# A change to a kernel

A Trainium2 kernel in raw Bass. Each change is traced through the code before it is run; then its result is given, and at the end why.

## The inputs

From the reference program:

~~~python
D_MODEL = 1024
BATCH = 1
SEQ = 256
DEPTH = 2
N_NSA_HEADS = 8
N_NSA_KV = 2
NSA_GROUP = N_NSA_HEADS // N_NSA_KV
N_SB_HEADS = 4
N_FOX_HEADS = 4
HEAD_DIM = D_MODEL // (N_NSA_HEADS + N_SB_HEADS + N_FOX_HEADS)
MIX_WIDTH = (N_NSA_HEADS + N_SB_HEADS + N_FOX_HEADS) * HEAD_DIM
ROPE_DIM = HEAD_DIM // 4
ROPE_THETA = 500000.0
CMP_BLOCK = 32
CMP_STRIDE = 16
CMP_HIDDEN = HEAD_DIM
SEL_BLOCK = 64
SEL_TOPK = 16
WINDOW = 512
Q_BLOCK = 128
SEL_Q_BLOCK = 32
MEM_LEN = 256
N_MEM_HEADS = 4
MEM_HEAD_DIM = 64
D_FF = 2816
CONV_WIDTH = 3
EPS = 1e-6
NSA_Q = N_NSA_HEADS * HEAD_DIM
NSA_KV = N_NSA_KV * HEAD_DIM
NSA_GATES = 3 * N_NSA_HEADS
SB_W = N_SB_HEADS * HEAD_DIM
FOX_W = N_FOX_HEADS * HEAD_DIM
IN_COLS = NSA_Q + 6 * NSA_KV + NSA_GATES + 3 * SB_W + 3 * FOX_W + N_FOX_HEADS
GRID_W = 64
CTX_LEN = 256
N_MIXERS = 2
RET_HEADS = 4
RET_QK_DIM = D_MODEL // RET_HEADS
RET_V_DIM = 2 * D_MODEL // RET_HEADS
RET_CHUNK = 128
DECAY_EXP_FWD = 5.0
DECAY_EXP_BWD = 5.5
def setup_inputs(seed=0):
    out = dict(first_inputs(seed))
    for name, value in second_inputs(seed + 1).items():
        if name != "x":
            out[name + "_2"] = value
    return out
def setup_inputs(seed=0):
    import zlib
    import numpy as np
    out = dict(_drawn_inputs(seed))
    spreads = {}
    factors = {'norm_mix': 3.144,
     'b_forget': 3.522,
     'cmp_pe_k': 8.0,
     'norm_cross': 8.0,
     'norm_mem': 8.0,
     'conv_b': 4.748,
     'norm_mix_2': 3.9,
     'norm_ffn_2': 6.535,
     'final_norm_2': 2.715}
    for name, (base, spread) in spreads.items():
        noise = np.random.default_rng([zlib.crc32(name.encode()), seed]).standard_normal(out[name].shape)
        drawn = base * np.exp(spread * noise) if base else spread * noise
        out[name] = __import__('jax').numpy.asarray(drawn.astype(out[name].dtype))
    for name, factor in factors.items():
        out[name] = (out[name] * factor).astype(out[name].dtype)
    return out
~~~

## The kernel

This version passes the check below. Parts that the changes do not touch are left out, as marked.

~~~python
import numpy as np
from contextlib import ExitStack
import concourse.bass as bass
from concourse import mybir
S = 256
D = 1024
KB = D // 128
DEPTH = 2
DH = 64
D_FF = 2816
FB = D_FF // 128
NC_BLK = 16
N_CMP = 15
CMP_L = 32
# ... lines 15 to 17 left out
PIECE = 1024
RING = 8
# ... lines 20 to 33 left out
def stage_table():
    table, r, p, j = [], 0, 0, 0
    for name, i, n, ada in STAGES:
        steps = n // 2
# ... lines 38 to 45 left out
TABLE, N_STREAM = stage_table()
# ... lines 47 to 58 left out
V_MIX = _take(2 * KB)
# ... lines 60 to 65 left out
V_PE = _take(DEPTH * 2 * CMP_L)
# ... lines 67 to 72 left out
NV = _v[0]
# ... lines 74 to 137 left out
        self.eng, self.sem, self.n, self.i, self.per = eng, sem, 0, None, 0
# ... lines 139 to 149 left out
def transformer(nc, xT_d, memT_d, ctxT_d, cond_d, stream_d, vecs_d, const_d, rope1_d, rope2_d, decay_d,
# ... lines 151 to 154 left out
    with ctx:
        def sb(name, shape, dt=F32):
            return ctx.enter_context(nc.sbuf_tensor(name, shape, dt))
        def sem(name):
            return ctx.enter_context(nc.semaphore(name))
# ... lines 160 to 162 left out
        WX = sb("WX", [128, PIECE], F32R)
# ... lines 164 to 166 left out
        AH, AL = AHs[:, :, :, 0:S], ALs[:, :, :, 0:S]
# ... lines 168 to 173 left out
        vecs = sb("vecs", [128, NV])
# ... lines 175 to 179 left out
        gw = sb("gw", [128, KB, 32])
        gwg = sb("gwg", [128, KB, 32])
# ... lines 182 to 197 left out
        cvs = sb("cv", [128, 2, S + 2])
        cv = cvs[:, :, 0:S]
# ... lines 200 to 208 left out
        def at(name, shape, kb, dt=F32):
            return nc.alloc_sbuf_tensor_at(name, shape, dt, offset=arena_at + kb * 1024)
        P = at("P", [128, 22, S], 0)
# ... lines 212 to 215 left out
        rows_k = at("rows_k", [128, CMP_L, 2 * NC_BLK], 44)
        PT = at("PT", [128, 2, 2, 512], 28)
        rope1 = at("rope1", [128, 2, S], 56)
        VCb = at("VCb", [128, 4, 128], 58)
        mq = at("mq", [128, 2, S], 60)
        sT = mq
# ... lines 222 to 228 stand in the diff
        FH = at("FH", [128, FB, S], 0, F32R)
        FL = at("FL", [128, FB, S], 22, F32R)
        Q2 = at("Q2", [128, 8, S], 0)
        G2 = at("G2", [128, 16, S], 8)
        K2 = at("K2", [128, 8, 2 * S], 24)
        W2 = at("W2", [128, RET_HEADS, 4, S], 24)
# ... lines 235 to 238 left out
        rope2 = at("rope2", [128, 4 * S], 56)
# ... lines 240 to 244 left out
        accs = ctx.enter_context(nc.psum_tensor("accs", [128, 4, 512], F32))
        projs = ctx.enter_context(nc.psum_tensor("projs", [128, 2, 512], F32))
        acc = [accs[:, i, :] for i in range(4)]
        proj = [projs[:, i, :] for i in range(2)]
        ob = [ctx.enter_context(nc.psum_tensor(f"ob{i}", [128, 512], F32)) for i in range(2)]
        misc = ob[1]
# ... lines 251 to 256 stand in the diff
            sem(n) for n in ("in_rope1", "in_rope2", "in_gw", "in_w1v", "in_w1k", "in_w2"))
        in_decay = [sem("in_decay0"), sem("in_decay1")]
        arrived = [sem(f"arrived{r}") for r in range(RING)]
        loaded = sem("loaded")
        consumed = sem("consumed")
        wh_ready = sem("wh_ready")
        mm_done = sem("mm_done")
        bank_free = [sem("bank_free0"), sem("bank_free1")]
        sq_ready, sq_used, rms_ready = sem("sq_ready"), sem("sq_used"), sem("rms_ready")
        t_ready, nh_ready, nl_ready = sem("t_ready"), sem("nh_ready"), sem("nl_ready")
        x_ready = sem("x_ready")
        a_chain, v_chain, p_chain = sem("a_chain"), sem("v_chain"), sem("p_chain")
        setup_a, setup_v, setup_p = sem("setup_a"), sem("setup_v"), sem("setup_p")
        gwg_ready, gate_mm, gates_ready, fa_ready, fl_ready, fw_ready, cc_mm, cc_ready = (
            sem(n) for n in ("gwg_ready", "gate_mm", "gates_ready", "fa_ready", "fl_ready", "fw_ready", "cc_mm", "cc_ready"))
        in_swap, swap_used, cos_done, rope_done = sem("in_swap"), sem("swap_used"), sem("cos_done"), sem("rope_done")
        swap_zero = sem("swap_zero")
        turn_mm, turned = sem("turn_mm"), sem("turned")
        kb_ready, part_mm, part_ready, hid_mm, hid_ready, cmp_mm, kc_ready, vc_ready, zero_ready = (
            sem(n) for n in ("kb_ready", "part_mm", "part_ready", "hid_mm", "hid_ready", "cmp_mm", "kc_ready", "vc_ready", "zero_ready"))
        st_mm, st_ready, cs_mm, cs_ready, ce_ready, pc_ready, pct_mm, pct_ready = (
            sem(n) for n in ("st_mm", "st_ready", "cs_mm", "cs_ready", "ce_ready", "pc_ready", "pct_mm", "pct_ready"))
        sc_ready, max_ready, exp_ready, p_ready, t_mm, pt_ready, pv_done = (
            sem(n) for n in ("sc_ready", "max_ready", "exp_ready", "p_ready", "t_mm", "pt_ready", "pv_done"))
        ln_ready, sp_ready, cut_ready = (sem(n) for n in ("ln_ready", "sp_ready", "cut_ready"))
        oh_ready, ol_ready = sem("oh_ready"), sem("ol_ready")
        tap_ready, silu_ready, prod_ready, fh_ready, fl2_ready = (
            sem(n) for n in ("tap_ready", "silu_ready", "prod_ready", "fh_ready", "fl2_ready"))
        in_cond, mod_ready, ret_sc, ret_w, ret_o, ret_g, ret_sq, ret_ms, ret_rms, ret_t, ret_h, ret_l = (
            sem(n) for n in ("in_cond", "mod_ready", "ret_sc", "ret_w", "ret_o", "ret_g", "ret_sq", "ret_ms", "ret_rms", "ret_t", "ret_h", "ret_l"))
        y_ready, out_done, ret_v = sem("y_ready"), sem("out_done"), sem("ret_v")
        both_ready = sem("both_ready")
        sum_ready, ms_done, gl_ready, gate_sum, conv_ready = (
            sem(n) for n in ("sum_ready", "ms_done", "gl_ready", "gate_sum", "conv_ready"))
        bank_done = sem("bank_done")
        still_ready = sem("still_ready")
# ... lines 293 to 301 left out
        def finish(units):
            for n, u in enumerate(units):
                u["ends"] = n + 1 == len(units) or units[n + 1]["b"] != u["b"]
                u["starts"] = n == 0 or units[n - 1]["b"] != u["b"]
            return units
        def count(units, kind):
            return sum(u["kind"] == kind for u in units)
        def tiles(un):
# ... lines 310 to 315 stand in the diff
            return mod[:, 48 * layer + KB * c:48 * layer + KB * c + KB]
        def is_first(step):
            return type(step) is int and step == 0
        def loop(eng, steps, step, chain=None, per=0, peel=0):
            for i in range(peel):
                step(i, False)
            if steps > 1:
# ... lines 323 to 326 left out
                if chain:
                    chain.leave(steps - 1)
            step(steps - 1, True)
        @block.sync
# ... lines 331 to 342 stand in the diff
                if r >= LAG:
                    sp.wait_ge(arrived[r - LAG], 16)
                    sp.sem_inc(loaded, 1)
            sp.dma_start(rope1[:], rope1_d).then_inc(in_rope1, 16)
            def ask(r, turn, s):
                sp.wait_ge(consumed, r - (RING - 1))
                sp.dma_start(ring[:, s, :], stream_d[r]).then_inc(arrived[s], 16)
                back = (s - LAG) % RING
                sp.wait_ge(arrived[back], turn * 16 + (16 if back < s else 0))
                sp.sem_inc(loaded, 1)
            full = N_STREAM // RING
# ... lines 354 to 358 left out
            for r in range(N_STREAM - LAG, N_STREAM):
                sp.wait_ge(arrived[r % RING], 16 * (r // RING + 1))
                sp.sem_inc(loaded, 1)
            for kb in range(KB):
                sp.wait_ge(y_ready, kb + 1)
                sp.dma_start(out_d[:, kb, :], ybuf[:, kb, :]).then_inc(out_done, 16)
            sp.wait_ge(out_done, 16 * KB)
        @block.scalar
        def _(act):
# ... lines 368 to 370 left out
            def split(r, s):
                act.wait_ge(loaded, r + 1)
                A(WH[:, s, :], ring[:, r % RING, :], ACT.Copy).then_inc(wh_ready, 1)
# ... lines 374 to 376 left out
            def split_both(r):
                act.wait_ge(loaded, r + 1)
                A(WH[:, 0, :], ring[:, r % RING, :], ACT.Copy).then_inc(wh_ready, 2)
            def weights(k, evac=None, per=0, peel=0, before=None, tail=None, after=None, evac_first=False, banks=True, late=None, raw=None):
                st = TABLE[k]
                def step(i, last):
                    if last and raw:
                        split_ahead(TABLE[k + 1]["r0"] + 1)
                        act.wait_ge(mm_done, i * 2 + (st["p0"] + 1))
                        split_both(TABLE[k + 1]["r0"])
                        raw()
                        return
                    if late and is_first(i):
                        late()
                    if late and is_first(i) and not last:
                        for s in range(2):
                            act.wait_ge(mm_done, st["p0"] + s + 1)
                            split(next_piece(st, i, s), s)
                        if evac:
                            evac(0, 0)
                        return
                    for s in range(2):
                        if last and s == 1 and tail:
                            tail()
                        act.wait_ge(mm_done, i * 2 + (st["p0"] + s + 1))
                        if before:
                            before(i, s)
                        if evac and evac_first:
                            evac(i, s)
                        if not last:
                            split(next_piece(st, i, s), s)
                        elif k + 1 < len(TABLE):
                            split(TABLE[k + 1]["r0"] + s, s)
                        if late and evac and s == 0 and type(i) is int and i == 1:
                            evac(0, 1)
                            continue
                        if late and evac and s == 1 and type(i) is int and i == 1:
                            evac(1, 0)
                        if evac and not evac_first:
                            evac(i, s)
# ... lines 417 to 424 left out
            def upper(step, count):
                act.wait_ge(prod_ready, count)
                A(FH[:, step, :], prod[:], ACT.Copy).then_inc(fh_ready, 1)
# ... lines 428 to 496 left out
            def attend(units):
                u0, U = n["u"], len(units)
                def exps(v):
                    u, un = u0 + v, units[v]
                    prob, score = prob_of(u), scores_of(u)
                    if un["kind"] == "stick":
# ... lines 503 to 507 left out
                        A(prob[:, :, 0:384], prob[:, :, 0:384], ACT.Ln, bias=1.0).then_inc(ln_ready, 1)
# ... lines 509 to 516 left out
                    ins.then_inc(exp_ready, 1)
                    n["soft"] += 1
                def turned_copy(v):
                    u, un = u0 + v, units[v]
                    act.wait_ge(t_mm, u + 1)
                    if u >= 2:
                        act.wait_ge(pv_done, u - 1)
                    w = 512 if un["kind"] == "full" else 384
# ... lines 525 to 531 stand in the diff
                    n["o"] += 1
                exps(0)
                for v in range(U):
# ... lines 535 to 537 left out
                    if v and units[v - 1]["ends"]:
                        out_block(v - 1)
                out_block(U - 1)
                n["u"] += U
            act.preload_act_table(ACT.Sqrt)
            for i in range(DEPTH):
# ... lines 544 to 551 stand in the diff
                    for kb in range(4, KB):
                        raw_high(gain, kb, 0)
                    split(0, 0)
                    act.wait_ge(loaded, 2)
                    A(WX[:], ring[:, 1, :], ACT.Copy).then_inc(wh_ready, 1)
                    act.wait_ge(in_ones, 16)
                    raw_squares()
                def memory_kv(step, s):
                    A((mq if step == 0 else mk)[:, s, :], proj[s][:, 0:S], ACT.Copy).then_inc(bank_free[s], 1)
                def turned_out(t, dst, bank):
                    act.wait_ge(turn_mm, 4 * i + t + 1)
                    A(dst, bank.rearrange("p (a n) -> p a n", a=4), ACT.Copy).then_inc(turned, 1)
                def memory_high(*blocks):
                    for kb in blocks:
                        high(n["scaled"], kb, sel=1)
# ... lines 567 to 579 stand in the diff
                    if step == 2:
                        swap(1, 1, 9, 2)
# ... lines 582 to 585 left out
                    if step == 0:
                        act.wait_ge(mm_done, TABLE[k0]["p0"])
                        act.dma_start(gw[:], gw_d[i]).then_inc(in_gw, 16)
# ... lines 589 to 595 left out
                    if step == 3 and i == 0:
                        root()
                        act.dma_start(crow[:], cond_d[0:1, :].to_broadcast([128, PIECE])).then_inc(in_cond, 16)
                        act.dma_start(crow_ctx[:], cond_d[1:2, :].to_broadcast([128, PIECE])).then_inc(in_cond, 16)
# ... lines 600 to 604 left out
                    if step == 5:
# ... lines 606 to 608 left out
                        A(csum[:], accs[:, 0:2, 0:DH], ACT.Copy).then_inc(part_ready, 1)
                        memory_high(0, 1)
                    if step == 6:
# ... lines 612 to 616 left out
                        A(hidk[:], acc[2][0:64, 2 * NC_BLK:4 * NC_BLK].rearrange("p (g n) -> p g n", g=2), ACT.Silu).then_inc(hid_ready, 1)
# ... lines 618 to 666 left out
                def up(step, s):
# ... lines 668 to 681 left out
                    if s == 1:
                        act.wait_ge(conv_ready, step * 2 + (n["conv"] + 1))
                        A(cv[:, 0, :], cv[:, 0, :], ACT.Silu).then_inc(silu_ready, 1)
# ... lines 685 to 694 left out
            def second_ffn(k, layer):
                def swiglu(step, s):
                    if s == 0:
                        if is_first(step):
                            act.preload_act_table(ACT.Silu)
                        act.wait_ge(bank_free[0], step + (n["q"] + 2))
                        A(cv[:, 0, :], cv[:, 0, :], ACT.Silu, bias=cvs[:, 0, S:S + 1]).then_inc(silu_ready, 1)
# ... lines 702 to 710 left out
            def gained_square(kb):
                act.wait_ge(sq_used, 8 * n["norm"] + kb + 5)
                A(scr1[:, kb % 4, :], x[:, kb, :], ACT.Square, scale=vecs[:, V_FINAL1 + kb:V_FINAL1 + kb + 1]).then_inc(sq_ready, 1)
# ... lines 714 to 728 left out
            n["x"] += 8
            def swap(rot, steps):
# ... lines 731 to 739 stand in the diff
                if step in (0, 1):
                    act.wait_ge(in_ctx, 16)
# ... lines 742 to 749 left out
            def gate(i, s):
                A(G2[:, i * 2 + s, :], proj[s][:, 0:S], ACT.Silu).then_inc(bank_free[s], 1)
# ... lines 752 to 755 left out
            def keys(i, s):
                A(K2[:, i * 2 + s, :], proj[s][:], ACT.Copy, scale=256 ** -0.5).then_inc(bank_free[s], 1)
# ... lines 758 to 762 left out
            def ret_root(h):
                act.wait_ge(ret_ms, h + 1)
                A(rms[:], proj[0][:, 0:S], ACT.Sqrt, bias=eps, scale=1.0 / 512).then_inc(ret_rms, 1)
            def ret_high(h):
                act.wait_ge(ret_t, h + 1)
                A(GH[:, 4 * h:4 * h + 4, :], G2[:, 4 * h:4 * h + 4, :], ACT.Copy).then_inc(ret_h, 1)
            def values(i, s):
                h, part = divmod(2 * i + s, 4)
                if part == 3:
                    for t in range(2):
                        A(V2[:, h % 2, t, :], acc[t], ACT.Copy).then_inc(ret_v, 1)
            def heads(i, s):
                h, part = divmod(2 * i + s, 4)
# ... lines 776 to 810 left out
        def _(dve):
# ... lines 812 to 845 left out
            def weights(k, evac=None, per=0, peel=False, before=None, gate=None, into_x=False, after=None, raw=None, ahead=None, late=None):
                st = TABLE[k]
                def part(i, last):
                    def ada(a):
# ... lines 850 to 950 left out
            def low(m, kb, sel=0, shift=None):
                dve.wait_ge(nh_ready, 8 * m + kb + 1)
                hi = AH[:, kb, sel, :].bitcast(F32)
# ... lines 954 to 973 left out
            def attend(units):
# ... lines 975 to 983 left out
                def second(v):
                    u, un = u0 + v, units[v]
                    prob = prob_of(u)
# ... lines 987 to 992 left out
                    dve.wait_ge(exp_ready, n["soft"] + 1)
# ... lines 994 to 1024 left out
            dve.wait_ge(setup_v, 3)
            dve.sem_inc(bank_free[0], 1)
            dve.sem_inc(bank_free[1], 1)
# ... lines 1028 to 1034 stand in the diff
                    split(0, 0, 0)
                    split_ahead(1, 1)
# ... lines 1037 to 1043 stand in the diff
                    dve.wait_ge(cos_done, 4 * i + part + 1)
                    V.tensor_tensor(P[:, b0:b0 + nb, :], P[:, b0:b0 + nb, :], cv[:, 0:nb, :], ALU.add).then_inc(rope_done, 1)
                    dve.wait_ge(rope_done, 4 * i + part + 1)
                def memory_scaled(*blocks):
                    for kb in blocks:
                        scaled(n["split"], memT, gain_m, kb, rstd_m)
                def memory_low(*blocks):
# ... lines 1051 to 1080 stand in the diff
                        V.scalar_tensor_tensor(out=fa[:], in0=fu[:], scalar=-1.0, in1=fu[:], op0=ALU.mult, op1=ALU.max).then_inc(fa_ready, 1)
                        memory_low(0, 1)
                        memory_scaled(4, 5)
# ... lines 1084 to 1098 left out
                    if step == 9:
# ... lines 1100 to 1106 left out
                        V.tensor_tensor(cs[:], cs[:], cmx[:].unsqueeze(3).to_broadcast([128, 2, 8, NC_BLK]), ALU.subtract).then_inc(cs_ready, 1)
                    if step == 10:
# ... lines 1109 to 1113 left out
                        V.tensor_tensor(cs[:], cs[:], cmx[:].unsqueeze(3).to_broadcast([128, 2, 8, NC_BLK]), ALU.mult).then_inc(pc_ready, 1)
                def mixed(step, s):
# ... lines 1116 to 1121 left out
                    ins.then_inc(bank_free[s], 1)
# ... lines 1123 to 1191 left out
            def second_ffn(k, layer):
                def product(step, s):
                    V.tensor_tensor(cvs[:, s, :], bank(step, s)[:, 0:S + 2], rstd1[:], ALU.mult).then_inc(bank_free[s], 1)
                    if s == 1:
                        dve.wait_ge(bank_free[1], step + (n["q"] + 2))
# ... lines 1197 to 1207 left out
                if layer == 0:
                    weights(k + 1, gate=mod_of(layer, 5), into_x=True, raw=(gs[:, 2, :], 0, mod_of(1, 0)), ahead=lambda: modulations(1))
                else:
# ... lines 1211 to 1217 stand in the diff
                dve.wait_ge(cos_done, 4 * DEPTH + rot + 1)
                V.tensor_tensor(what[:, 2 * h:2 * h + 2, 0:S], what[:, 2 * h:2 * h + 2, 0:S], cv[:], ALU.add).then_inc(rope_done, 1)
                dve.wait_ge(rope_done, 4 * DEPTH + rot + 1)
            def context(step):
                if step == 0:
                    dve.wait_ge(in_rope2, 16)
                    for kb in range(KB):
                        V.scalar_tensor_tensor(out=x[:, kb, :], in0=x[:, kb, :], scalar=vecs[:, V_FINAL1 + kb:V_FINAL1 + kb + 1], in1=rstd[:],
# ... lines 1226 to 1234 stand in the diff
                if step in (6, 8):
                    for kb in range(2 * step - 12, 2 * step - 8):
# ... lines 1237 to 1240 left out
            weights(K, after=context)
            weights(K + 1, after=lambda step: context(4 + step))
# ... lines 1243 to 1251 stand in the diff
                dve.wait_ge(ret_sc, h + 1)
                dve.wait_ge(in_decay[h % 2], 16 * (h // 2 + 1))
                for b in range(2):
                    V.tensor_tensor(W2[:, h, 2 * b:2 * b + 2, :].rearrange("p a n -> p (a n)"), proj[b],
# ... lines 1256 to 1262 left out
            def normed(h):
# ... lines 1264 to 1266 left out
                V.tensor_tensor(g4, g4, rstd[:].unsqueeze(1).to_broadcast([128, 4, S]), ALU.mult).then_inc(ret_t, 1)
# ... lines 1268 to 1271 left out
            def values(i, s):
                h, part = divmod(2 * i + s, 4)
                if part == 3:
                    for t in range(2, 4):
                        V.tensor_copy(V2[:, h % 2, t, :], acc[t]).then_inc(ret_v, 1)
            def heads(i, s):
# ... lines 1278 to 1286 stand in the diff
                if part == 3:
                    if h + 1 < RET_HEADS:
                        decayed(h + 1)
                    gated(h)
                if part == 0 and h:
                    normed(h - 1)
# ... lines 1293 to 1302 left out
            def conv_in(i, s):
                V.tensor_tensor(cvs[:, s, :], bank(i, s)[:, 0:S + 2], rstd1[:], ALU.mult).then_inc(bank_free[s], 1)
                if s == 1:
                    dve.wait_ge(bank_free[1], i + (n["q"] + 2))
# ... lines 1307 to 1323 left out
            def conv_gate(i, s):
                V.tensor_tensor(cvs[:, s, :], proj[s][:, 0:S + 2], rstd1[:], ALU.mult).then_inc(bank_free[s], 1)
                dve.wait_ge(bank_free[s], i + (n["q"] + 2))
# ... lines 1327 to 1336 left out
            norm(x, vecs[:, V_FINAL:V_FINAL + KB], final=(ybuf, y_ready))
        @block.gpsimd
        def _(pool):
            G = nc.gpsimd
            G.memset(still[:], 0.0).then_inc(still_ready, 1)
# ... lines 1342 to 1348 stand in the diff
            q = 0
            for i in range(DEPTH):
                def compressed_rows(which, blk, out):
                    pe0 = V_PE + (2 * i + which) * CMP_L
                    for g in range(2):
                        own = slice(64 * g, 64 * g + 64)
                        src = P[own, blk, :].rearrange("p (n r) -> p r n", r=16)
                        for half in range(2):
                            ins = G.tensor_tensor(out[own, 16 * half:16 * half + 16, NC_BLK * g:NC_BLK * g + N_CMP], src[:, :, half:half + N_CMP],
                                                  vecs[own, pe0 + 16 * half:pe0 + 16 * half + 16].unsqueeze(2).to_broadcast([64, 16, N_CMP]),
                                                  ALU.add)
                            ins.then_inc(kb_ready, 1)
                    pool.wait_ge(kb_ready, 8 * i + (4 if which else 8))
                def cosine(part, b0, nb):
                    pool.wait_ge(in_swap, 64 * (4 * i + part + 1))
# ... lines 1364 to 1369 stand in the diff
                cosine(0, 8, 1)
                cosine(1, 9, 2)
                pool.wait_ge(cos_done, 4 * i + 2)
                pool.wait_ge(rope_done, 4 * i + 1)
# ... lines 1374 to 1386 left out
                with pool.Fori(0, FB) as step:
                    pool.wait_ge(fh_ready, step + (n["fh"] + 1))
                    G.tensor_tensor(FL[:, bass.ds(step, 1), :].squeeze(1), prod[:], FH[:, bass.ds(step, 1), :].squeeze(1).bitcast(F32),
                                    ALU.subtract).then_inc(fl2_ready, 1)
                n["fh"] += FB
            pool.wait_ge(in_rope2, 16)
            rot = 0
            for what in (Q2, K2):
                for h in range(RET_HEADS):
                    pool.wait_ge(in_swap, 64 * 4 * DEPTH + 32 * (rot + 1))
                    G.tensor_tensor(what[:, 2 * h:2 * h + 2, 0:S], what[:, 2 * h:2 * h + 2, 0:S],
                                    rope2[:, 0:2 * S].rearrange("p (a n) -> p a n", a=2), ALU.mult).then_inc(cos_done, 1)
                    rot += 1
            pool.wait_ge(mm_done, TABLE[DEPTH * len(FIRST) + 6]["p0"])
            G.memset(CU[:, :, 0:1], 0.0).then_inc(p_chain, 1)
            G.memset(CU[:, :, S + 1:S + 2], 0.0).then_inc(p_chain, 1)
# ... lines 1403 to 1405 left out
        def _(pe):
            T = nc.tensor
            n = dict(norm=0, split=0, raw=0, q=0, u=0, soft=0, o=0, bank=0)
            def mm(out, lhsT, rhs, start, stop):
                return T.matmul(out, lhsT, rhs, start=start, stop=stop, skip_group_check=True)
            def turn_over(count, bank=ob[0]):
                for _ in range(count):
                    mm(bank[:], still[:, 0:128], still[:], True, True)
            def upper(s, t):
                return WH[:, s, 128 * t:128 * t + 128]
# ... lines 1416 to 1430 left out
            def make(k, hi, lo, w=S, fresh=False, after=None, raw=False):
                st = TABLE[k]
# ... lines 1433 to 1443 stand in the diff
                        pe.wait_ge(consumed, piece_place(st, i, s) + 1)
                        for kb in range(KB):
                            ins = mm(banks[s][:, 0:w], lower(s, kb), hi(kb), False, kb == KB - 1)
                        ins.then_inc(mm_done, 1)
                def first_step():
                    pe.wait_ge(wh_ready, st["p0"] + 2)
                    for s in range(2):
                        pe.wait_ge(bank_free[s], q)
                    for kb in range(KB):
                        pe.wait_ge(nh_ready, normed + kb + 1)
                        for s in range(2):
                            mm(proj[s][:, 0:w], upper(s, kb), hi(kb), kb == 0, False)
                        pe.wait_ge(nl_ready, normed + kb + 1)
                        for s in range(2):
                            mm(proj[s][:, 0:w], upper(s, kb), lo(kb), False, False)
                    for s in range(2):
                        pe.wait_ge(consumed, piece_place(st, 0, s) + 1)
                        for kb in range(KB):
                            ins = mm(proj[s][:, 0:w], lower(s, kb), hi(kb), False, kb == KB - 1)
                        ins.then_inc(mm_done, 1)
# ... lines 1464 to 1475 stand in the diff
                            mm(proj[s][:, 0:w], upper(0, kb) if s == 0 else WX[:, 128 * kb:128 * kb + 128], lo(kb), False, False)
                    summed(0)
                    summed(1)
                    for s in range(2):
                        pe.wait_ge(consumed, piece_place(st, 0, s) + 1)
                        for kb in range(KB):
                            if s == 0 and kb == 5:
                                pe.wait_ge(sum_ready, n["raw"] + 1)
                                mm(misc[:, S:2 * S], ones, rms[:], True, True).then_inc(ms_done, 1)
                            ins = mm(proj[s][:, 0:w], lower(s, kb), hi(kb), False, kb == KB - 1)
# ... lines 1486 to 1492 stand in the diff
                    first_step()
                elif alone:
                    step(0)
# ... lines 1496 to 1508 stand in the diff
                n["q"] += st["steps"]
            def add(k, hi, lo, after_first=None, until=None):
                st = TABLE[k]
                def half(t):
                    return acc[t // 2][:, t % 2 * S:t % 2 * S + S]
                def step(i, first):
                    for s in range(2):
                        pe.wait_ge(wh_ready, i * 2 + (st["p0"] + s + 1))
                        for t in range(8):
                            mm(half(t), upper(s, t), hi(i, s), first and s == 0 and t % 2 == 0, False)
                            mm(half(t), upper(s, t), lo(i, s), False, False)
                        pe.wait_ge(consumed, piece_place(st, i, s) + 1)
                        for t in range(8):
                            ins = mm(half(t), lower(s, t), hi(i, s), False, False)
                        ins.then_inc(mm_done, 1)
                def last_step(i, first):
                    for s in range(2):
                        pe.wait_ge(wh_ready, i * 2 + (st["p0"] + s + 1))
# ... lines 1527 to 1562 left out
            def attend(units, before=None, fill=0):
                u0, U = n["u"], len(units)
                softs = [n["soft"] + sum(w["kind"] != "stick" for w in units[:v + 1]) for v in range(U)]
                both = (0, 64)
                def scores(v):
                    u, un = u0 + v, units[v]
                    score = scores_of(u)
                    if v >= 2:
                        pe.wait_ge(exp_ready, softs[v - 2])
# ... lines 1572 to 1595 left out
                def turn(v):
                    u, un = u0 + v, units[v]
                    prob = prob_of(u)
                    if un["kind"] == "stick":
                        pe.wait_ge(cut_ready, sum(w["kind"] == "stick" for w in units[:v + 1]) + n["stick"])
                        for g in range(2):
                            bank, sp = scores_of(u)[:, g, :], prob[:, g, :]
                            mm(bank[:, 0:256], const[:, C_NTRI:C_NTRI + 128], sp[:, 0:256], False, False)
                            mm(bank[:, 256:384], const[:, C_NTRI:C_NTRI + 128], sp[:, 256:384], False, False)
                            mm(bank[:, 128:256], const[:, C_NONE:C_NONE + 128], sp[:, 256:384], False, False)
                        for g in range(2):
                            bank = scores_of(u)[:, g, :]
                            mm(bank[:, 0:128], identb[:], mkqb[:], False, False)
                            ins = mm(bank[:, 256:384], identb[:], mkqb[:], False, True)
# ... lines 1610 to 1621 stand in the diff
                    bank = ob[(n["o"]) % 2]
                    if un["starts"]:
# ... lines 1624 to 1627 left out
                    pe.wait_ge(pt_ready, u + 1)
# ... lines 1629 to 1632 left out
                    for g in range(2):
                        ins = mm(bank[64 * g:64 * g + 64, q0:256], vt[:, un["v"] + 1, 64 * g:64 * g + 64], PT[:, u % 2, g, 256:512 - q0], False, True)
                    ins.then_inc(pv_done, 1)
                    if un["ends"]:
                        n["o"] += 1
# ... lines 1638 to 1643 stand in the diff
                    turn(v)
                    if v:
# ... lines 1646 to 1658 left out
            for i in range(DEPTH):
# ... lines 1660 to 1680 left out
                def aside(step):
# ... lines 1682 to 1689 left out
                    if step == 4:
                        pe.wait_ge(gwg_ready, i + 1)
# ... lines 1692 to 1827 left out
            for p in range(16):
                h, part = divmod(p, 4)
# ... lines 1830 to 1866 left out
def outputs_first(w):
    kb, nb = w.shape[0] // 128, w.shape[1] // 128
# ... lines 1869 to 1875 left out
def layout(inp):
# ... lines 1877 to 1909 left out
    ada = np.concatenate([pieces["ada", i] for i in range(DEPTH)])
    for at, (name, i, n, per_step) in enumerate(STAGES):
        assert len(pieces[name, i]) == n, (name, len(pieces[name, i]), n)
        st, w = TABLE[at], pieces[name, i]
        stream[st["r0"]], stream[st["r0"] + 1] = w[0], w[1]
        for step in range(st["steps"]):
# ... lines 1916 to 1921 left out
    for at, name in ((V_MIX, "norm_mix"), (V_CROSS, "norm_cross"), (V_MEM, "norm_mem"), (V_FFN, "norm_ffn"),
                     (V_CW, "conv_w"), (V_CB, "conv_b"), (V_ADAB, "ada_b_2"),
                     (V_MIX2, "norm_mix_2"), (V_FFN2, "norm_ffn_2"), (V_CW2, "conv_w_2")):
# ... lines 1925 to 1927 left out
    for i in range(DEPTH):
        for which, name in ((0, "cmp_pe_k"), (1, "cmp_pe_v")):
            at = V_PE + (2 * i + which) * CMP_L
# ... lines 1931 to 1934 left out
    gw = np.stack([np.concatenate([a["w_in"][i][:, 1280:1304], a["w_in"][i][:, f0:], np.zeros((D, 4), np.float32)], 1)
# ... lines 1936 to 1938 left out
    return dict(xT=features_first(a["x"][0]), memT=features_first(a["mem"][0]), ctxT=features_first(a["ctx_2"][0]),
                cond=np.ascontiguousarray(np.stack([a["c_2"][0], a["c_ctx_2"]])), stream=stream, vecs=v, const=constants(), rope1=rope_first(), rope2=rope_second(), decay=decays().reshape(RET_HEADS, 128, 4 * S),
                gw=np.ascontiguousarray(gw), w1=np.ascontiguousarray(w1), w2=np.ascontiguousarray(w2))
# ... lines 1942 to 1952 left out
~~~

## The check

Each version is built for the chip and then run in the instruction-level simulator with its race detector on. The run must end, and the outputs must be finite and agree with the reference within bounds. A version can fail by a data race, a semaphore race, a deadlock, NaN or inf, wrong values, a read of memory that it has not written, or a refusal by the build. The simulator fills memory that was never written with NaN and refuses most reads of bytes that still belong to an earlier tile.

## Change 1, to the kernel above

~~~diff
--- before.py
+++ after.py
@@ -222,7 +222,7 @@
         mk = at("mk", [128, 2, S], 62)
         us = mk
         Vm = at("Vm", [128, 4, 128], 64)
-        swapped = at("swapped", [128, 2, S], 66)
+        swapped = [at("swapped0", [128, 2, S], 66), mq]
         cprod = at("cprod", [128, PIECE], 68)
         rows_v = at("rows_v", [128, CMP_L, 2 * NC_BLK], 72)
         crow_ctx = at("crow_ctx", [128, PIECE], 76)
@@ -251,6 +251,7 @@
         ident = const[:, C_ID:C_ID + 128]
         ones = const[:, C_ONES:C_ONES + 128]
         eps = const[:, C_EPS:C_EPS + 1]
+        in_gain = sem("in_gain")
         in_x, in_x2, in_mem, in_vec, in_ones, in_const, in_ctx = (
             sem(n) for n in ("in_x", "in_x2", "in_mem", "in_vec", "in_ones", "in_const", "in_ctx"))
         in_rope1, in_rope2, in_gw, in_w1v, in_w1k, in_w2 = (
@@ -310,6 +311,8 @@
             return ((0, 0, 256), (1, 256, 256)) if un["kind"] == "full" else ((0, 0, 128), (1, 128, 256))
         def scores_of(u):
             return accs[:, 2 * (u % 2):2 * (u % 2) + 2, :]
+        def turned_of(u, un):
+            return scores_of(u) if un["kind"] == "full" else projs
         def prob_of(u):
             return scr[:, 4 * (u % 2):4 * (u % 2) + 4, :].rearrange("p (g a) n -> p g (a n)", g=2)
         def mod_of(layer, c):
@@ -331,12 +334,13 @@
         def _(sp):
             early = C_EPS + 1
             sp.dma_start(const[:, 0:early], const_d[:, 0:early]).then_inc(in_ones, 16)
+            sp.dma_start(vecs[:, V_MIX:V_MIX + KB], vecs_d[:, V_MIX:V_MIX + KB]).then_inc(in_gain, 16)
             sp.dma_start(x[:, 0:4, :], xT_d[:, 0:4, :]).then_inc(in_x, 16)
             sp.dma_start(x[:, 4:8, :], xT_d[:, 4:8, :]).then_inc(in_x2, 16)
-            sp.dma_start(vecs[:], vecs_d).then_inc(in_vec, 16)
             for r in range(RING):
                 sp.dma_start(ring[:, r, :], stream_d[r]).then_inc(arrived[r], 16)
                 if r == 2:
+                    sp.dma_start(vecs[:, V_MIX + KB:], vecs_d[:, V_MIX + KB:]).then_inc(in_vec, 16)
                     sp.dma_start(const[:, early:], const_d[:, early:]).then_inc(in_const, 16)
                 if r == 3:
                     sp.dma_start(memT[:], memT_d).then_inc(in_mem, 16)
@@ -525,7 +529,7 @@
                     if un["kind"] == "stick":
                         A(PT[:, u % 2, :, 0:w], scores_of(u)[:, :, 0:w], ACT.Exp).then_inc(pt_ready, 1)
                     else:
-                        A(PT[:, u % 2, :, 0:w], projs[:, :, 0:w], ACT.Copy).then_inc(pt_ready, 1)
+                        A(PT[:, u % 2, :, 0:w], turned_of(u, un)[:, :, 0:w], ACT.Copy).then_inc(pt_ready, 1)
                 def out_block(v):
                     act.wait_ge(pv_done, u0 + v + 1)
                     A(AH[:, units[v]["b"], 0, :], ob[n["o"] % 2][:, 0:S], ACT.Copy).then_inc(oh_ready, 1)
@@ -544,8 +548,8 @@
                 k0 = i * len(FIRST)
                 if i == 0:
                     gain = vecs[:, V_MIX:V_MIX + KB]
+                    act.wait_ge(in_gain, 16)
                     act.wait_ge(in_x, 16)
-                    act.wait_ge(in_vec, 16)
                     for kb in range(4):
                         raw_high(gain, kb, 0)
                     act.wait_ge(in_x2, 16)
@@ -567,13 +571,13 @@
                 def swap(part, step, b0, nb):
                     for s in range(2):
                         act.wait_ge(bank_free[s], n["q"] + step + 2)
-                    if i or part:
-                        act.wait_ge(swap_used, 4 * i + part)
+                    if i or part > 1:
+                        act.wait_ge(swap_used, 4 * i + part - 1)
                     else:
-                        act.wait_ge(swap_zero, 1)
+                        act.wait_ge(swap_zero, 2)
                     for r in (0, 64):
                         for dst, src in ((r, r + 8), (r + 8, r)):
-                            act.dma_start(swapped[dst:dst + 8, 0:nb, :], P[src:src + 8, b0:b0 + nb, :]).then_inc(in_swap, 16)
+                            act.dma_start(swapped[part % 2][dst:dst + 8, 0:nb, :], P[src:src + 8, b0:b0 + nb, :]).then_inc(in_swap, 16)
                 def aside(step):
                     if step == 1:
                         swap(0, 0, 8, 1)
@@ -731,9 +735,9 @@
                 what, h = (Q2, K2)[rot // 4], rot % 4
                 for s in range(2):
                     act.wait_ge(bank_free[s], n["q"] + steps + 1)
-                act.wait_ge(swap_used, 4 * DEPTH + rot)
+                act.wait_ge(swap_used, 4 * DEPTH + rot - 1)
                 for dst, src in ((0, 64), (64, 0)):
-                    act.dma_start(swapped[dst:dst + 64, :, :], what[src:src + 64, 2 * h:2 * h + 2, 0:S]).then_inc(in_swap, 16)
+                    act.dma_start(swapped[rot % 2][dst:dst + 64, :, :], what[src:src + 64, 2 * h:2 * h + 2, 0:S]).then_inc(in_swap, 16)
             def context(step):
                 if step < 4:
                     swap(step, step + 1)
@@ -1028,7 +1032,7 @@
             for i in range(DEPTH):
                 k0 = i * len(FIRST)
                 if i == 0:
-                    dve.wait_ge(in_vec, 16)
+                    dve.wait_ge(in_gain, 16)
                     dve.wait_ge(in_x, 16)
                     dve.wait_ge(in_x2, 16)
                     raw_lows(vecs[:, V_MIX:V_MIX + KB], 0)
@@ -1037,7 +1041,7 @@
                 gain_m = vecs[:, V_MEM + i * KB:V_MEM + (i + 1) * KB]
                 def sine(part, nb):
                     dve.wait_ge(in_swap, 64 * (4 * i + part + 1))
-                    V.tensor_tensor(cv[:, 0:nb, :], swapped[:, 0:nb, :],
+                    V.tensor_tensor(cv[:, 0:nb, :], swapped[part % 2][:, 0:nb, :],
                                     rope1[:, 1, :].unsqueeze(1).to_broadcast([128, nb, S]), ALU.mult).then_inc(swap_used, 1)
                     dve.wait_ge(swap_used, 4 * i + part + 1)
                 def turned_by(part, b0, nb):
@@ -1051,30 +1055,31 @@
                     for kb in blocks:
                         low(n["split"], kb, sel=1)
                 def aside(step):
-                    if step == 2:
+                    if step == 3:
+                        dve.wait_ge(in_gw, 16 * (i + 1))
+                        V.tensor_tensor(gwg[:], gw[:], vecs[:, V_MIX + i * KB:V_MIX + i * KB + KB].unsqueeze(2).to_broadcast([128, KB, 32]),
+                                        ALU.mult).then_inc(gwg_ready, 1)
                         if i == 0:
                             dve.wait_ge(in_rope1, 16)
                         sine(0, 1)
                         turned_by(0, 8, 1)
-                    if step == 3:
-                        sine(1, 2)
-                        turned_by(1, 9, 2)
-                        dve.wait_ge(in_gw, 16 * (i + 1))
-                        V.tensor_tensor(gwg[:], gw[:], vecs[:, V_MIX + i * KB:V_MIX + i * KB + KB].unsqueeze(2).to_broadcast([128, KB, 32]),
-                                        ALU.mult).then_inc(gwg_ready, 1)
                         if i == 0:
                             root(rstd_m)
                     if step == 4:
-                        sine(2, 2)
-                        turned_by(2, 0, 2)
+                        if i == 0:
+                            dve.wait_ge(in_vec, 16)
+                        sine(1, 2)
+                        turned_by(1, 9, 2)
                         memory_scaled(0, 1)
                         dve.wait_ge(gate_mm, i + 1)
                         V.tensor_tensor(prod[:], ob[0][:, 0:S], rstd, ALU.mult).then_inc(gl_ready, 1)
                     if step == 5:
+                        sine(2, 2)
+                        turned_by(2, 0, 2)
+                        memory_scaled(2, 3)
+                    if step == 6:
                         sine(3, 2)
                         turned_by(3, 2, 2)
-                        memory_scaled(2, 3)
-                    if step == 6:
                         dve.wait_ge(gates_ready, i + 1)
                         chain.link(V.tensor_tensor(fu[:], ob[0][:, 0:56].rearrange("p (t c) -> p t c", t=2)[:, :, 24:28],
                                                    vecs[:, V_BF + 4 * i:V_BF + 4 * i + 4].unsqueeze(1).to_broadcast([128, 2, 4]), ALU.add))
@@ -1211,7 +1216,7 @@
                     weights(k + 1, gate=mod_of(layer, 5), into_x=True)
             def sine(rot):
                 dve.wait_ge(in_swap, 64 * 4 * DEPTH + 32 * (rot + 1))
-                V.tensor_tensor(cv[:], swapped[:], rope2[:, 2 * S:4 * S].rearrange("p (a n) -> p a n", a=2), ALU.mult).then_inc(swap_used, 1)
+                V.tensor_tensor(cv[:], swapped[rot % 2][:], rope2[:, 2 * S:4 * S].rearrange("p (a n) -> p a n", a=2), ALU.mult).then_inc(swap_used, 1)
                 dve.wait_ge(swap_used, 4 * DEPTH + rot + 1)
             def turned_by(rot):
                 what, h = (Q2, K2)[rot // 4], rot % 4
@@ -1226,9 +1231,8 @@
                                                op0=ALU.mult, op1=ALU.mult).then_inc(x_ready, 1)
                     n["x"] += KB
                 if 2 <= step <= 5:
+                    sine(step - 2)
                     turned_by(step - 2)
-                if 1 <= step <= 4:
-                    sine(step - 1)
                 if step == 3:
                     root(rstd_m)
                     dve.wait_ge(in_ctx, 16)
@@ -1243,9 +1247,8 @@
             n["split"] += 1
             def keys(step):
                 if step >= 2:
+                    sine(step + 2)
                     turned_by(step + 2)
-                if step >= 1:
-                    sine(step + 3)
             weights(K + 2, after=keys)
             n["q"] += 4 + 8 + 4
             def decayed(h):
@@ -1278,9 +1281,10 @@
                 h, part = divmod(2 * i + s, 4)
                 if h == 0:
                     if part == 0:
+                        sine(6)
                         turned_by(6)
+                    if part == 1:
                         sine(7)
-                    if part == 1:
                         turned_by(7)
                     if part == 2:
                         decayed(0)
@@ -1342,7 +1346,8 @@
             n = dict(fh=0)
             links = 0
             stick = 0
-            G.memset(swapped[:], 0.0).then_inc(swap_zero, 1)
+            for buf in swapped:
+                G.memset(buf[:], 0.0).then_inc(swap_zero, 1)
             G.memset(rows_k[:], 0.0).then_inc(zero_ready, 1)
             G.memset(rows_v[:], 0.0).then_inc(zero_ready, 1)
             pool.wait_ge(zero_ready, 2)
@@ -1364,6 +1369,8 @@
                     G.tensor_tensor(P[:, b0:b0 + nb, :], P[:, b0:b0 + nb, :],
                                     rope1[:, 0, :].unsqueeze(1).to_broadcast([128, nb, S]), ALU.mult).then_inc(cos_done, 1)
                 pool.wait_ge(bank_free[1], q + 2)
+                if i == 0:
+                    pool.wait_ge(in_vec, 16)
                 compressed_rows(1, 15, rows_v)
                 if i == 0:
                     pool.wait_ge(in_rope1, 16)
@@ -1433,11 +1440,11 @@
                 q = n["q"] + 1
                 n["split"] += raw
                 normed = 8 * (n["split"] - 1)
-                def step(i, banks=proj, held=True):
+                def step(i, banks=proj, ago=0):
                     for s in range(2):
                         pe.wait_ge(wh_ready, i * 2 + (st["p0"] + s + 1))
-                        if held:
-                            pe.wait_ge(bank_free[s], i + q)
+                        if banks is proj:
+                            pe.wait_ge(bank_free[s], i + (q - ago))
                         for kb in range(KB):
                             mm(banks[s][:, 0:w], upper(s, kb), hi(kb), kb == 0, False)
                             mm(banks[s][:, 0:w], upper(s, kb), lo(kb), False, False)
@@ -1464,12 +1471,20 @@
                 def raw_step():
                     turn_over(2)
                     for s in range(2):
-                        pe.wait_ge(wh_ready, st["p0"] + s + 1)
+                        if k:
+                            pe.wait_ge(wh_ready, st["p0"] + s + 1)
                         pe.wait_ge(bank_free[s], q)
-                    for kb in range(KB):
-                        pe.wait_ge(nh_ready, normed + kb + 1)
+                    if k == 0:
                         for s in range(2):
-                            mm(proj[s][:, 0:w], upper(0, kb) if s == 0 else WX[:, 128 * kb:128 * kb + 128], hi(kb), kb == 0, False)
+                            pe.wait_ge(wh_ready, s + 1)
+                            for kb in range(KB):
+                                pe.wait_ge(nh_ready, kb + 1)
+                                mm(proj[s][:, 0:w], upper(0, kb) if s == 0 else WX[:, 128 * kb:128 * kb + 128], hi(kb), kb == 0, False)
+                    else:
+                        for kb in range(KB):
+                            pe.wait_ge(nh_ready, normed + kb + 1)
+                            for s in range(2):
+                                mm(proj[s][:, 0:w], upper(0, kb) if s == 0 else WX[:, 128 * kb:128 * kb + 128], hi(kb), kb == 0, False)
                     for kb in range(KB):
                         pe.wait_ge(nl_ready, normed + kb + 1)
                         for s in range(2):
@@ -1486,7 +1501,7 @@
                         ins.then_inc(mm_done, 1)
                     n["norm"] += 1
                     n["raw"] += 1
-                alone = min(2, st["steps"]) if raw else 1 if st["ada"] or fresh else 0
+                alone = min(3, st["steps"]) if raw else 1 if st["ada"] or fresh else 0
                 if raw:
                     raw_step()
                 elif fresh:
@@ -1496,13 +1511,16 @@
                 if after:
                     for i in range(st["steps"]):
                         if raw and i == 1:
-                            step(i, (acc[2], acc[3]), False)
+                            step(i, (acc[2], acc[3]))
+                        elif raw and i == 2:
+                            step(i, ago=1)
                         elif i >= alone:
                             step(i)
                         after(i)
                 else:
-                    if alone == 2:
-                        step(1, (acc[2], acc[3]), False)
+                    if alone == 3:
+                        step(1, (acc[2], acc[3]))
+                        step(2, ago=1)
                     if st["steps"] > alone:
                         with pe.Fori(alone, st["steps"]) as i:
                             step(i)
@@ -1610,12 +1628,12 @@
                         ins.then_inc(t_mm, 1)
                         return
                     pe.wait_ge(p_ready, softs[v])
-                    if u >= 1:
+                    if u >= 1 and un["kind"] != "full":
                         pe.wait_ge(pt_ready, u)
                     blocks = ((0, 0), (128, 256), (256, 128), (384, 384)) if un["kind"] == "full" else ((0, 0), (128, 128), (256, 256))
                     for g in range(2):
                         for src, dst in blocks:
-                            ins = T.transpose(projs[:, g, dst:dst + 128], prob[:, g, src:src + 128], ident)
+                            ins = T.transpose(turned_of(u, un)[:, g, dst:dst + 128], prob[:, g, src:src + 128], ident)
                     ins.then_inc(t_mm, 1)
                 def values(v):
                     u, un = u0 + v, units[v]
@@ -1638,6 +1656,9 @@
                 scores(0)
                 scores(1)
                 turn_over(fill, proj[0])
+                if units[0]["kind"] == "full":
+                    pe.wait_ge(exp_ready, softs[0])
+                    turn_over(fill, proj[0])
                 for v in range(U):
                     if v + 2 < U:
                         scores(v + 2)
~~~

### Trace

1. Hunks in order.
- `swapped` becomes a pair: arena kb 66 and `mq` (kb 60).
- New `in_gain` semaphore.
- `turned_of` sends "full" transposes to the `accs` bank pair of the unit instead of `projs`.
- The `vecs` load splits into gains (`in_gain`) and the rest (`in_vec`, after ring piece 2).
- `turned_copy` reads `turned_of`.
- ACT waits `in_gain`.
- Layer `swap`: wait loosened by one part, or to `swap_zero` 2; writes `swapped[part % 2]`.
- Retention `swap`: wait loosened by one; writes `swapped[rot % 2]`.
- DVE waits `in_gain`; `sine` reads by parity; `aside` runs the four sines at steps 3, 4, 5, 6 instead of 2, 3, 4, 5.
- Retention sines move next to their `turned_by`.
- Pool clears both buffers and waits `in_vec`.
- PE: raw step 2 waits `bank_free` one earlier; step 0 of stage 0 is reordered; `alone` becomes 3; full turns drop the `pt_ready` wait; a second `turn_over(fill, proj[0])` is added.

2. The `vecs` split. ACT and DVE start with columns `V_MIX:V_MIX+KB`, covered by `in_gain`. DVE step 3 at i=0 builds `gwg` from the same columns. `memory_scaled(0, 1)`, which uses `V_MEM`, comes in step 4 after `dve.wait_ge(in_vec, 16)`. Pool's `compressed_rows` reads `V_PE` after its own `in_vec` wait. Columns before `V_MIX` are loaded by neither DMA; the lines defining `_take` are left out, so whether `V_MIX` is 0 is not shown. Nothing printed reads a lower column.

3. Raw step banks. Stage 0 has q = 1. Step 0 uses `proj`, step 1 uses `acc[2]`, `acc[3]`, step 2 uses `proj` again. The first `proj` evacuation takes `bank_free` from 1 to 2. Step 2 with `ago=1` waits 2 + (1 - 1) = 2, exactly that evacuation. Step 3 waits 4, which includes the evacuation of step 2. The old wait for step 1's evacuation is not needed, since step 2 does not touch `acc`. If a raw stage had just two steps, the `else` branch would skip `step(1)`; the step counts are left out, so no claim follows.

4. Stage 0's reordered `raw_step`. Piece 0 waits `wh_ready` 1, set by `split(0, 0)`; piece 1 reads `WX` after `wh_ready` 2, set by ACT's copy into `WX`. `nh_ready` goes 1..8 and is already satisfied on the second pass. Each bank starts with `kb == 0`, and later matmuls into it accumulate. The order between the two banks carries no dependence. Closed.

5. Full turns in `accs`. Could `scores(v + 2)` be overwritten? The loop runs `scores(v + 2)` before `turn(v)`, and both share parity u%2, so a third full unit would be clobbered. The two full tiles cover all 256 queries, each with all 256 keys, and `g in range(2)` takes two heads per unit; with four memory heads this indicates U = 2, though the list's construction is left out. With two units `v + 2 < U` is never true. The transposes wait `p_ready`, after the exponent has read the scores. ACT's copy out waits `t_mm`, and PE's value matmuls wait `pt_ready`. The dropped `pt_ready` wait guarded `projs`, which these units no longer use. The extra `turn_over` writes `proj[0]`, as does the earlier one. No failure shown.

6. `mq` as second buffer. `G.memset(buf[:], 0.0).then_inc(swap_zero, 1)` clears both, and ACT waits 2 for parts 0 and 1. In layer 1 its other rows hold finite leftovers from layer 0, so no NaN comes from unwritten bytes. `rope2` spans kb 56 to 60 and ends where `mq` begins. Uses of `sT` are left out.

7. Reuse of each buffer. Part 2 waits `swap_used >= 4*i + 1`, so part 0's sine has read buffer 0. Part 3 waits 4*i + 2, so part 1 is read. In layer 1, part 0 waits 3 (part 2 of layer 0) and part 1 waits 4. Retention rot 0 waits 7, rot 1 waits 8. As far as the sines' reads go, the buffers themselves are protected from overwriting by these counts.

8. What about `in_swap`, which is still a single semaphore? Writers: four DMAs per part, each `.then_inc(in_swap, 16)`. Waiters: `dve.wait_ge(in_swap, 64 * (4 * i + part + 1))` and the same on Pool in `cosine`. Before the change, `swap(1)` waited `swap_used` 1, which follows `sine(0)`'s wait for 64, so part 0 had landed fully before part 1 was issued.

Now run i=0. ACT aside step 1: `swap(0, 0, 8, 1)` waits `swap_zero` 2 and issues four DMAs (0 to 64). ACT aside step 2: `swap(1, 1, 9, 2)` waits `bank_free[s]` at n["q"]+3 and `swap_zero` 2, which is already met. Neither wait follows part 0's DMAs: `bank_free` counts projection evacuations, and DVE's `sine(0)` is now in `aside` step 3. Pool's `cosine(0)` waits for part 0, but ACT does not wait on `cos_done` in the printed `swap`.

So eight DMAs, worth 128, may be in flight on `in_swap`. A wait for 64 can be met with, say, 48 from part 0 and 16 from part 1, while one row group of `swapped[0]` is not written.

9. Could queue order save this? Both sets are issued from ACT. The Trainium skill's DMA page states that completion is not FIFO per issuing engine, and warns of just this case: two DMAs in flight sharing a semaphore let a wait pass early on the later one's increments, with one semaphore needed per in-flight slot. Several left-out lines lie in ACT's `aside`, but between the issues the printed code has steps 1 and 2 adjacent, with no wait on `in_swap` shown. The question stays open against the code: the wait is ambiguous.

10. The pattern continues. Part 2 waits only for part 0's sine, so part 1 may still be landing, and the wait for 128 can take part 2's increments. In retention, rot waits 4*DEPTH + rot - 1: rot 0 and rot 1 can both be in flight against `64 * 4 * DEPTH + 32`. The same DMAs also leave `sine` reading `swapped` before its landing is proved, a data race as a consequence; the semaphore itself is ambiguous first.

11. Weighing. The bank moves, the `vecs` split and the full turns hold on the printed lines. The pair of buffers allows two groups of DMAs on `in_swap` at once, and the first wait, for 64 in layer 0, can be met by different increments. That holds by the ordering structure, whatever the timing. Forecast: the race detector is expected to report a semaphore race on `in_swap`; a data race on `swapped` is the lesser alternative.

Verdict before the run: it fails with a semaphore race (chance of passing: 10 in 100).

### Result

The version failed with a semaphore race.

~~~text
SemaphoreRace: DVE (I-2614) waits for semaphore $151 in_swap >= 64, which can be met by Activation (I-305) (incremented it to 16), Activation (I-306) (incremented it to 32), Activation (I-307) (incremented it to 48), Activation (I-308) (incremented it to 64) and also by Activation (I-323) (incremented it to 80), Activation (I-324) (incremented it to 96), Activation (I-325) (incremented it to 112), Activation (I-326) (incremented it to 128): on hardware the wait may pass after either.
~~~

## Trying a fix

Step 8 of the trace found this fault. I-305 to I-308 are likely part 0's four DMAs and I-323 to I-326 part 1's; DVE I-2614 waits for `in_swap` 64. Each buffer needs its own semaphore, in the layers and, per step 10, in retention.

~~~diff
--- before.py
+++ after.py
@@ -271,5 +271,6 @@
         gwg_ready, gate_mm, gates_ready, fa_ready, fl_ready, fw_ready, cc_mm, cc_ready = (
             sem(n) for n in ("gwg_ready", "gate_mm", "gates_ready", "fa_ready", "fl_ready", "fw_ready", "cc_mm", "cc_ready"))
-        in_swap, swap_used, cos_done, rope_done = sem("in_swap"), sem("swap_used"), sem("cos_done"), sem("rope_done")
+        in_swap = [sem("in_swap0"), sem("in_swap1")]
+        swap_used, cos_done, rope_done = sem("swap_used"), sem("cos_done"), sem("rope_done")
         swap_zero = sem("swap_zero")
         turn_mm, turned = sem("turn_mm"), sem("turned")
@@ -578,5 +579,5 @@
                     for r in (0, 64):
                         for dst, src in ((r, r + 8), (r + 8, r)):
-                            act.dma_start(swapped[part % 2][dst:dst + 8, 0:nb, :], P[src:src + 8, b0:b0 + nb, :]).then_inc(in_swap, 16)
+                            act.dma_start(swapped[part % 2][dst:dst + 8, 0:nb, :], P[src:src + 8, b0:b0 + nb, :]).then_inc(in_swap[part % 2], 16)
                 def aside(step):
                     if step == 1:
@@ -738,5 +739,5 @@
                 act.wait_ge(swap_used, 4 * DEPTH + rot - 1)
                 for dst, src in ((0, 64), (64, 0)):
-                    act.dma_start(swapped[rot % 2][dst:dst + 64, :, :], what[src:src + 64, 2 * h:2 * h + 2, 0:S]).then_inc(in_swap, 16)
+                    act.dma_start(swapped[rot % 2][dst:dst + 64, :, :], what[src:src + 64, 2 * h:2 * h + 2, 0:S]).then_inc(in_swap[rot % 2], 16)
             def context(step):
                 if step < 4:
@@ -1041,5 +1042,5 @@
                 gain_m = vecs[:, V_MEM + i * KB:V_MEM + (i + 1) * KB]
                 def sine(part, nb):
-                    dve.wait_ge(in_swap, 64 * (4 * i + part + 1))
+                    dve.wait_ge(in_swap[part % 2], 64 * (2 * i + part // 2 + 1))
                     V.tensor_tensor(cv[:, 0:nb, :], swapped[part % 2][:, 0:nb, :],
                                     rope1[:, 1, :].unsqueeze(1).to_broadcast([128, nb, S]), ALU.mult).then_inc(swap_used, 1)
@@ -1216,5 +1217,5 @@
                     weights(k + 1, gate=mod_of(layer, 5), into_x=True)
             def sine(rot):
-                dve.wait_ge(in_swap, 64 * 4 * DEPTH + 32 * (rot + 1))
+                dve.wait_ge(in_swap[rot % 2], 64 * 2 * DEPTH + 32 * (rot // 2 + 1))
                 V.tensor_tensor(cv[:], swapped[rot % 2][:], rope2[:, 2 * S:4 * S].rearrange("p (a n) -> p a n", a=2), ALU.mult).then_inc(swap_used, 1)
                 dve.wait_ge(swap_used, 4 * DEPTH + rot + 1)
@@ -1366,5 +1367,5 @@
                     pool.wait_ge(kb_ready, 8 * i + (4 if which else 8))
                 def cosine(part, b0, nb):
-                    pool.wait_ge(in_swap, 64 * (4 * i + part + 1))
+                    pool.wait_ge(in_swap[part % 2], 64 * (2 * i + part // 2 + 1))
                     G.tensor_tensor(P[:, b0:b0 + nb, :], P[:, b0:b0 + nb, :],
                                     rope1[:, 0, :].unsqueeze(1).to_broadcast([128, nb, S]), ALU.mult).then_inc(cos_done, 1)
@@ -1401,5 +1402,5 @@
             for what in (Q2, K2):
                 for h in range(RET_HEADS):
-                    pool.wait_ge(in_swap, 64 * 4 * DEPTH + 32 * (rot + 1))
+                    pool.wait_ge(in_swap[rot % 2], 64 * 2 * DEPTH + 32 * (rot // 2 + 1))
                     G.tensor_tensor(what[:, 2 * h:2 * h + 2, 0:S], what[:, 2 * h:2 * h + 2, 0:S],
                                     rope2[:, 0:2 * S].rearrange("p (a n) -> p a n", a=2), ALU.mult).then_inc(cos_done, 1)
~~~

Each buffer's next DMAs follow, through `swap_used`, the sine that waited for its previous ones, so no wait can count a later group. Two parts per layer bring each semaphore to 256 before retention, and each rotation adds 32. The new risks are one more semaphore, a left-out use of `in_swap`, and a hidden clash of `mq` with its other users, such as `sT`. These look smaller than the fault closed, so a pass is expected. Chance of passing: 84 in 100.

The patched version passed the check.

The run confirms that a semaphore per buffer with rescaled counts passes; it was not run on a chip. The patch cures the fault: each wait counts only its own buffer's DMAs, and the two groups may still overlap. It gives up nothing of the change beyond one more semaphore. Layer and retention sites were mended together, so neither is proven alone. The link from instruction numbers to parts, marked likely, rests on left-out lines.

## Why change 1 failed

A wait proves that a DMA landed only if its count cannot be filled by an increment that it does not count and that is ordered neither after the wait nor after the increments it counts. The rule comes from the message and the Trainium skill's DMA page: completion is not FIFO per issuing engine, and the page advises one semaphore per in-flight slot. Before the change, `swap_used` held back each next group until the previous sine had waited. On hardware, `sine` may read rows not yet landed (not run).

The trace in hindsight. The forecast was right. Steps 8 and 9 decided it, and they hold: the two groups carry 128 against a wait for 64, with no order between them.

Steps 3, 5 and 6 rest partly on left-out lines, step 5 on an inferred U = 2. The patched version keeps those hunks and passes, which settles them for the simulator only. The data race named in step 10 goes with the semaphores per parity.

To carry over. When a DMA target is doubled so that a second group may be issued before a wait has proved the first landed, check that no wait for one group can be met by the other's increments. A completion semaphore per in-flight slot with rescaled wait counts gives this; so does ordering the second group's issue after a wait for the first, at the price of the overlap.
